# A change to a kernel

A Trainium2 kernel in Tile for eight cores. Each change is traced through the code before it is run; then its result is given, and at the end why.

## The inputs

From the reference program:

~~~python
D_MODEL = 1024
BATCH = 1
SEQ = 1024
DEPTH = 1
CHUNK = 64
N_MEM = 256
RMS_EPS = 1e-6
ATT_HEADS = 16
ATT_KV_HEADS = 2
ATT_HEAD_DIM = 64
ATT_GROUP = ATT_HEADS // ATT_KV_HEADS
ATT_DIM = ATT_HEADS * ATT_HEAD_DIM
KV_DIM = ATT_KV_HEADS * ATT_HEAD_DIM
ATT_WINDOW = 128
WIN_CHUNKS = ATT_WINDOW // CHUNK
BAND = WIN_CHUNKS * CHUNK
NEG_INF = -1e30
RWKV_HEAD = 64
RWKV_HEADS = D_MODEL // RWKV_HEAD
RWKV_DIM = RWKV_HEADS * RWKV_HEAD
LORA_W = 64
LORA_A = 64
LORA_G = 128
RWKV_SHIFT_SIZES = (RWKV_DIM, RWKV_DIM, RWKV_DIM, LORA_W, LORA_A, LORA_G)
RWKV_SHIFT_DIM = 3 * RWKV_DIM + LORA_W + LORA_A + LORA_G
GN_EPS = 64e-5
IN_SIZES = (ATT_DIM, KV_DIM, KV_DIM, RWKV_SHIFT_DIM, D_MODEL, D_MODEL)
D_IN = ATT_DIM + 2 * KV_DIM + RWKV_SHIFT_DIM + 2 * D_MODEL
X_HEADS = 4
X_HEAD_DIM = D_MODEL // X_HEADS
D_FF = 2816
kernel_name = 'hybrid_swa_sinks_rwkv7_macaron_block'
~~~

The reference program's inputs, by name, type and shape, before any split over the cores:

~~~text
x: bfloat16 [1, 1024, 1024]
mem: bfloat16 [1, 256, 1024]
ffn1_norm: bfloat16 [1, 1024]
ffn1_w_gate: bfloat16 [1, 1024, 2816]
ffn1_w_up: bfloat16 [1, 1024, 2816]
ffn1_w_down: bfloat16 [1, 2816, 1024]
mix_norm: bfloat16 [1, 1024]
w_in: bfloat16 [1, 1024, 6656]
attn_sinks: bfloat16 [1, 16]
rwkv_mu: bfloat16 [1, 3328]
rwkv_w0: bfloat16 [1, 1024]
rwkv_w2: bfloat16 [1, 64, 1024]
rwkv_a0: bfloat16 [1, 1024]
rwkv_a2: bfloat16 [1, 64, 1024]
rwkv_g2: bfloat16 [1, 128, 1024]
rwkv_k_k: bfloat16 [1, 1024]
rwkv_k_a: bfloat16 [1, 1024]
rwkv_r_k: bfloat16 [1, 16, 64]
rwkv_ln_w: bfloat16 [1, 1024]
rwkv_ln_b: bfloat16 [1, 1024]
w_out: bfloat16 [1, 1024, 1024]
cross_norm: bfloat16 [1, 1024]
mem_norm: bfloat16 [1, 1024]
w_cq: bfloat16 [1, 1024, 1024]
w_ckv: bfloat16 [1, 1024, 2048]
w_co: bfloat16 [1, 1024, 1024]
ffn2_norm: bfloat16 [1, 1024]
ffn2_w_gate: bfloat16 [1, 1024, 2816]
ffn2_w_up: bfloat16 [1, 1024, 2816]
ffn2_w_down: bfloat16 [1, 2816, 1024]
final_norm: bfloat16 [1024]
~~~

## The kernel

This version passes the check below. Parts that the changes do not touch are left out, as marked.

~~~python
import numpy as np
import concourse.bass as bass
from concourse import mybir
from concourse.replica_groups import get_cc_xor_peer_info
BF = mybir.dt.bfloat16
F32 = mybir.dt.float32
F16 = mybir.dt.float16
AF = mybir.ActivationFunctionType
OP = mybir.AluOpType
AX = mybir.AxisListType
GROUPS = [list(range(8))]
KAPPA = float(np.exp(-0.5))
LEVELS = [1, 2, 4, 8, 16, 32]
def input_shard_spec():
    C = ("core_a", "core_b", "hbm")
    return {
        "ffn1_w_gate": (None, None, "hbm"),
        "ffn1_w_up": (None, None, "hbm"),
        "ffn1_w_down": (None, "hbm", None),
        "ffn2_w_gate": (None, None, "hbm"),
        "ffn2_w_up": (None, None, "hbm"),
        "ffn2_w_down": (None, "hbm", None),
# ... lines 23 to 34 left out
def _consts():
    r = np.arange(128)
    P, S = r // 64, r % 64
    ident = np.eye(128)
    same = P[:, None] == P[None, :]
    strict = same & (S[:, None] < S[None, :])
    incl = same & (S[:, None] <= S[None, :])
    gmask = np.concatenate([strict, incl], axis=1)
# ... lines 43 to 80 left out
def kernel(tc, ins, outs):
# ... lines 82 to 84 left out
    pe, dv, act, pool, sp = nc.tensor, nc.vector, nc.scalar, nc.gpsimd, nc.sync
# ... lines 86 to 90 left out
    pid = sp.partition_id()
    def mm(o, l, r, start=True, stop=True, chk=False):
        return pe.matmul(o, l, r, start=start, stop=stop, skip_group_check=chk)
    def after(a, b):
        tc.add_manual_dep(a.ins, b.ins.name, mybir.DependencyInfo(mybir.DependencyClass.NoSync, mybir.DependencyReason.DATA), reason="order")
    with tc.sbuf_pool(name="const", bufs=1) as cp, \
# ... lines 97 to 101 left out
        x_bf = early.tile([128, 2, 1024], BF, name="x_bf")
# ... lines 103 to 105 left out
        cst = cp.tile([128, carr.shape[1]], BF, name="cst")
        rows1 = cp.tile([8, 128], BF, name="rows1")
        sp.dma_start(out=rows1[:], in_=ins["ffn1_norm"][0].rearrange("(a b) -> a b", b=128))
        sp.dma_start(out=cst[:, 0:coff["gmask"][0]], in_=c_dram[:, 0:coff["gmask"][0]])
        def C(k):
            o, n = coff[k]
            return cst[:, o:o + n]
        ident = C("ident")
        id16_t = cp.tile([128, 128], F16, name="id16")
        dv.tensor_copy(id16_t[:], ident)
        id16 = id16_t[:]
        rows = cp.tile([42, 128], BF, name="rows")
        RI = {}
        PCS = {"ffn1_norm": cp.tile([128, 8], F32, name="pcol1")}
        pcol = cp.tile([128, 42], F32, name="pcol")
        ompc = cp.tile([128, 42], F32, name="ompc")
        hcol = cp.tile([128, 5], F32, name="hcol")
        nhalf = cp.tile([128, 8], F32, name="nhalf")
# ... lines 124 to 147 left out
        def col(nm, i=0):
            return pcol[:, RI[nm] + i:RI[nm] + i + 1]
        def omc(nm, i=0):
            return ompc[:, RI[nm] + i:RI[nm] + i + 1]
        xf = wk.tile([128, 1024], F32, name="xf")
        def warm(ps, n, lhs, rhs):
            scr = ps.tile([128, 512], F32, tag="ps", name="warm")
            for _ in range(n):
                mm(scr[:, 0:rhs.shape[-1]], lhs, rhs)
        CH = [(0, 256), (256, 256), (512, 256), (768, 256), (1024, 256), (1280, 128)]
        small = []
        def ffn_weights(nm, eng, wp, gate=None):
            g, u = ins[nm + "_w_gate"][0], ins[nm + "_w_up"][0]
            gt, ut = [], []
            for i, (o, n_) in enumerate(CH):
                for w_, l_, t_ in ((g, gt, "g"), (u, ut, "u")):
                    a = wp.tile([128, 8, n_], BF, tag=f"{t_}{i}", name=f"{nm}{t_}{i}")
# ... lines 165 to 171 left out
        def ffn_down(nm, eng, wp, gate=None):
            d, dt_ = ins[nm + "_w_down"][0], []
            for i, (o, n_) in enumerate(CH):
                a = wp.tile([128, n_ // 128, 1024], BF, tag=f"d{i}", name=f"{nm}d{i}")
                if gate is not None:
                    pool.tensor_copy(a[0:1, 0, 0:1], gate[0:1, 0, 0:1])
                eng.dma_start(out=a[:], in_=d[o:o + n_, :].rearrange("(f p) d -> p f d", p=128))
                for _ in range(2):
                    if small:
                        eng.dma_start(**small.pop(0))
                dt_.append(a)
            return dt_
        last_pow, lcopy = [None], [None]
        def rstd_of(src, tagp, wk, follow=None):
            junk = wk.tile([128, 1024], BF, tag="junk", bufs=1, name="junk" + tagp)
            ss = wk.tile([128, 2], F32, tag="ss", bufs=2, name="ss" + tagp)
            for q in range(2):
                j_ = act.activation(junk[:, 512 * q:512 * q + 512], src[:, 512 * q:512 * q + 512], AF.Square, scale=1.0 / 32, accum_out=ss[:, q:q + 1])
                if follow is not None:
                    after(j_, follow)
            r = wk.tile([128, 1], F32, tag="rs", bufs=2, name="rs" + tagp)
            (pool if follow is None else dv).tensor_scalar(ss[:, 0:1], ss[:, 0:1], 1e-6, None, OP.add)
            act.activation(r[:], ss[:, 1:2], AF.Ln, bias=ss[:, 0:1])
            last_pow[0] = act.activation(r[:], r[:], AF.Exp, scale=-0.5)
            return r
        def norm_T(src, gain, dst, tagp, ps, wk, defer=False):
            r = rstd_of(src, tagp, wk)
            h = wk.tile([128, 1024], F16, tag="hrow", bufs=2, name="h" + tagp)
# ... lines 200 to 202 left out
            for q in range(2):
                pt = ps.tile([128, 4, 128], F16, tag="ps", name=f"pt{q}" + tagp)
# ... lines 205 to 214 left out
        pair_no = [0]
        def pair_send(dst, src):
            pair_no[0] += 1
            with tc.collective(replica_groups=GROUPS, shared_outs=[dst], sems=1, stream=f"pair{pair_no[0]}") as cc:
                (sm_,) = cc.sems
                for arm in tc.SwitchCoreId([mybir.EngineType.Pool], n=128):
                    peer = get_cc_xor_peer_info(arm.logical, 1)
                    cc.remote_dma(dst, src, remote_sem=sm_, pid=peer.peer_pid, routing_id=peer.peer_routing_id,
                                  dma_engine_mask=peer.peer_dma_mask)
                cc.wait_inc(sm_, bin(peer.peer_dma_mask).count("1"), acquire=[dst])
        def ffn(nm, hT, w, ps, wk, mid=None, mid_pe=None):
            lastm = None
            gt, ut, dt_ = w
            a = wk.tile([128, 11, 256], F16, tag="ffact", bufs=1, name="ffact" + nm)
            for i, (o, n_) in enumerate(CH):
                nf = n_ // 128
                pg = ps.tile([128, 2, 256], F32, tag="ps", name="pg")
                pu = ps.tile([128, 2, 256], F32, tag="ps", name="pu")
# ... lines 233 to 237 left out
                s = wk.tile([128, 2, 256], F16, tag="silu", bufs=2, name="silu")
# ... lines 239 to 241 left out
            pout = wk.tile([128, 1024], F16, tag="pout", bufs=1, name="pout" + nm)
            prcv = wk.tile([128, 1024], F16, tag="prcv", bufs=1, name="prcv" + nm)
            for t in (1, 0):
                pd = [ps.tile([128, 512], F32, tag="ps", name=f"pd{q}") for q in range(2)]
# ... lines 246 to 269 left out
        w2a2 = wm.tile([128, 128], BF, name="w2a2")
        small.append(dict(out=w2a2[0:64, :], in_=ins["rwkv_w2"][0]))
        small.append(dict(out=w2a2[64:128, :], in_=ins["rwkv_a2"][0]))
        g2 = wm.tile([128, 128], BF, name="g2")
        small.append(dict(out=g2[:], in_=ins["rwkv_g2"][0]))
        lnwb = wm.tile([128, 2, 128], BF, name="lnwb")
        small.append(dict(out=lnwb[:, 0, :], in_=ins["rwkv_ln_w"][0].partition_broadcast(128)))
        small.append(dict(out=lnwb[:, 1, :], in_=ins["rwkv_ln_b"][0].partition_broadcast(128)))
        skb = wm.tile([128, 1], BF, name="skb")
        for hh in range(2):
            small.append(dict(out=skb[64 * hh:64 * hh + 64, :], in_=ins["attn_sinks"][0, hh:hh + 1].partition_broadcast(64)))
        memt = early.tile([128, 2, 1024], BF, tag="xmem", name="memt")
# ... lines 282 to 287 left out
        wl = early.tile([128, 8, 512], BF, name="wl", bufs=1)
        sp.dma_start(out=wl[:, :, 0:256], in_=w_in[:, 4352:4608].rearrange("(kt p) f -> p kt f", p=128))
        sp.dma_start(out=wl[:, :, 256:512], in_=w_in[:, 1024:1280].rearrange("(kt p) f -> p kt f", p=128))
        wckv = early.tile([128, 8, 256], BF, name="wckv", bufs=1)
# ... lines 292 to 294 left out
        wz = wm.tile([128, 8, 384], F32, name="wz")[:].bitcast(BF)
        sel = wm.tile([128, 192], BF, name="sel")
        sp.dma_start(out=sel[:], in_=sel_dram[bass.ds(pid, 1), :, :].rearrange("a p f -> (a p) f"))
        ali = wm.tile([128, 256], F32, name="ali")
        sp.dma_start(out=ali[:], in_=ali_dram[bass.ds(pid, 1), :, :].rearrange("a p f -> (a p) f"))
        def load_wz(rcv, sect):
            for i in sect:
                base = (2304, 1280, 3328, 0, 4608, 5632)[i]
                o = 128 * (1, 0, 2, 3, 4, 5)[i]
                pool.tensor_copy(wz[0:1, 0, o:o + 1], rcv[0:1, 0:1])
                sp.dma_start(out=wz[:, :, o:o + 128],
                             in_=w_in[:, bass.ds(pid * 128 + base, 128)].rearrange("(kt p) f -> p kt f", p=128))
        hT_all = wm.tile([128, 2, 8, 256], F32, name="hT_all")[:].bitcast(F16).rearrange("p c r (k t) -> p c r k t", k=4)
        hT1 = wm.tile([128, 8, 128], F16, name="hT1")
        kvmem = wm.tile([128, 8, 512], F16, name="kvmem")
        ckv_my = wm.tile([128, 512], F16, name="ckv_my")
        u_all = wm.tile([128, 8, 258], F32, name="u_all")[:].bitcast(F16)
        u_my = wm.tile([128, 516], F16, name="u_my")
        pool.memset(u_my[:, 514:516], 0.0)
        def allgather(dst, src, pat="R p f -> S p R f", stream=None):
            with tc.collective(replica_groups=GROUPS, shared_outs=[dst], sems=1, stream=stream) as cc:
                (recv,) = cc.sems
                inc = cc.remote_dma_broadcast_einops(dst, src, remote_sem=recv, repeat=pat)
                cc.wait_inc(recv, inc, acquire=[dst])
        A1a = wm.tile([128, 8, 1024], BF, name="A1a")
        with tc.psum_pool(name="ps1", bufs=8) as ps:
            pr = ps.tile([128, 8], BF, tag="ps", name="pr1")
# ... lines 322 to 324 left out
            hTf = early.tile([128, 2, 8, 128], F16, tag="hTf", bufs=1, name="hTf1")
# ... lines 326 to 330 left out
            hmem = [early.tile([128, 1024], F16, name=f"hmem{a}") for a in range(2)]
            memT = early.tile([128, 8, 256], F16, tag="hTf", bufs=1, name="memT")
            def mid_pe(lact):
                pr = ps.tile([128, 42], BF, tag="ps", name="pr")
                pe.transpose(pr[:], rows[:], ident[0:42, 0:42])
                dv.tensor_copy(pcol[:], pr[:])
                dv.tensor_scalar(ompc[:], pcol[:], -1.0, 1.0, OP.mult, OP.add)
                o = RI["rwkv_w0"]
                dv.tensor_scalar(hcol[:, 0:4], pcol[:, o:o + 4], 0.5, None, OP.mult)
                dv.tensor_scalar(hcol[:, 4:5], hcol[:, 3:4], -1.0, 1.0, OP.mult, OP.add)
                for a in range(2):
                    r = rstd_of(memt[:, a, :], f"mm{a}", early, follow=lact)
                    lm = dv.tensor_scalar(hmem[a][:], memt[:, a, :], r[:], None, OP.mult)
                return lm
            def mem_T(a, m_=None):
                pt = ps.tile([128, 8, 128], F16, tag="ps", name=f"ptmm{a}")
                for k in range(8):
                    t_ = pe.transpose(pt[:, k, :], hmem[a][:, 128 * k:128 * k + 128], id16)
                    if m_ is not None and k == 0:
                        after(t_, m_)
                gc = pcol[:, RI["mem_norm"]:RI["mem_norm"] + 8]
                return dv.tensor_tensor(memT[:, :, 128 * a:128 * a + 128], pt[:], gc.unsqueeze(2).to_broadcast([128, 8, 128]), OP.mult)
# ... lines 353 to 356 left out
            with tc.collective(replica_groups=GROUPS, shared_outs=[hT_all], sems=2) as cc:
# ... lines 358 to 360 left out
                for c in range(2):
                    cc.wait_inc(cc.sems[c], inc, acquire=[hT_all[:, c]])
            after(act.preload_act_table_set("exp_and_others"), lcopy[0])
            pus = [ps.tile([128, 2, 128], F32, tag="ps", name=f"pul{i}") for i in range(2)]
# ... lines 365 to 370 left out
            for i in range(2):
                umx = early.tile([128, 128], F16, tag="umx", bufs=2, name="umx")
# ... lines 373 to 376 left out
            pm = ps.tile([128, 512], F32, tag="ps", name="pm")
# ... lines 378 to 387 left out
        wo_f = wm.tile([128, 8, 512], F32, name="wo_t")
        wo_t = wo_f[:].bitcast(BF)
        mT_my = wm.tile([128, 8, 128], F16, name="mT_my")
        mT = wm.tile([128, 8, 128], F16, name="mT")
        with tc.psum_pool(name="psf", bufs=2) as psf, tc.sbuf_pool(name="mix", bufs=1) as mx:
            _mix(tc, nc, mx, psf, mm, dict(
                C=C, ident=ident, id16=id16, hT_all=hT_all, u_all=u_all, wz=wz, col=col, omc=omc, w2a2=w2a2, g2=g2,
                lnwb=lnwb, skb=skb, sel=sel, ali=ali, mT_my=mT_my, A1a=A1a, ins=ins, after=after, hcol=hcol, cst=cst, wo_f=wo_f, wo_t=wo_t, nhalf=nhalf))
        with tc.collective(replica_groups=GROUPS, shared_outs=[mT[:]], sems=1) as cc:
            (recv,) = cc.sems
            inc = cc.remote_dma_broadcast_einops(mT[:], mT_my[:], remote_sem=recv, rearrange="R p S f -> S p R f")
            cc.wait_inc(recv, inc, acquire=[mT[:]])
        with tc.sbuf_pool(name="wpost", bufs=1) as wq_p:
            wo, wq = A1a, wo_t
# ... lines 402 to 405 left out
            fnw = wq_p.tile([128, 1024], BF, name="fnw")
            pool.dma_start(out=fnw[:], in_=ins["final_norm"][:].partition_broadcast(128))
            every = wo_t
            with tc.psum_pool(name="ps3", bufs=8) as ps:
                xw = wq_p.tile([128, 128], BF, name="xw")
                def proj(lhs, w, scale=None):
                    pd = [ps.tile([128, 512], F32, tag="ps", name="pj") for _ in range(2)]
                    for q in range(2):
                        for k in range(8):
                            mm(pd[q][:], lhs[:, k, :], w[:, k, 512 * q:512 * q + 512], start=k == 0, stop=k == 7)
                    for q in range(2):
                        dv.tensor_tensor(xf[:, 512 * q:512 * q + 512], pd[q][:], xf[:, 512 * q:512 * q + 512], OP.add)
                        if q == 0:
                            pool.tensor_copy(xw[:], xf[:, 0:128])
# ... lines 420 to 422 left out
                hc = wq_p.tile([128, 8, 128], F16, name="hc")
                rcr = norm_T(xf[:], "cross_norm", hc[:], "cr", ps, wq_p, defer=True)
                qT = wq_p.tile([128, 8, 128], F16, name="qT")
                for g in range(2):
                    pq = ps.tile([128, 4, 128], F32, tag="ps", name="pq")
# ... lines 428 to 431 left out
                pb = wq_p.tile([128, 4, 256], F16, name="pb")
                wtiles = qT[:, 4, :]
                for g in range(2):
                    pscore = ps.tile([128, 2, 256], F32, tag="ps", name="pscore")
# ... lines 436 to 439 left out
                    mxv = wq_p.tile([128, 2], F32, tag="mxv", bufs=2, name="mxv")
                    dv.tensor_reduce(mxv[:], pscore[:], AX.X, OP.max)
                    nm = wq_p.tile([128, 2], F32, tag="nm", bufs=2, name="nm")
                    dv.tensor_scalar(nm[:], mxv[:], rcr[:], -1.0, OP.mult, OP.mult)
                    sm = wq_p.tile([128, 2], F32, tag="sm", bufs=2, name="sm")
                    pe_ = wq_p.tile([128, 2, 256], F32, tag="pexp", bufs=2, name="pexp")
                    for hh in range(2):
                        act.activation(pe_[:, hh, :], pscore[:, hh, :], AF.Exp, bias=nm[:, hh:hh + 1], scale=rcr[:], accum_out=sm[:, hh:hh + 1])
                    rc = wq_p.tile([128, 2], F32, tag="rc", bufs=2, name="rc")
# ... lines 449 to 452 left out
                pT = wq_p.tile([128, 8, 128], F16, name="pT")
                ptp = ps.tile([128, 8, 128], F16, tag="ps", name="ptp")
# ... lines 455 to 457 left out
                oT = wq_p.tile([128, 8, 128], F16, name="oT")
                for g in range(2):
                    po = ps.tile([128, 4, 128], F32, tag="ps", name="po")
# ... lines 461 to 467 left out
                hT2 = wq_p.tile([128, 2, 8, 128], F16, tag="hT2", bufs=1, name="hTf2")
# ... lines 469 to 474 left out
                fin = wq_p.tile([128, 1024], BF, name="fin")
                NP = 4
# ... lines 477 to 481 left out
                evp = every.rearrange("p r f -> p (r f)").rearrange("p (i r f) -> p i r f", i=NP, r=8)
                with tc.collective(replica_groups=GROUPS, shared_outs=[every], sems=NP, stream="fin") as cc:
                    for arm in tc.SwitchCoreId([mybir.EngineType.Pool], n=128):
                        r_ = arm.logical % 8
                        if r_:
                            peer = get_cc_xor_peer_info(arm.logical, r_)
                            for i, q in enumerate(ps_):
                                cc.remote_dma(evp[:, i, r_, :], fin[:, q], remote_sem=cc.sems[i], pid=peer.peer_pid, routing_id=peer.peer_routing_id,
                                              dma_engine_mask=peer.peer_dma_mask)
                        else:
                            cc.wait_entry_barrier(synchronizes=[])
                            inc = sum(bin(get_cc_xor_peer_info(arm.logical + k, k).peer_dma_mask).count("1") for k in range(1, 8))
                            for i in range(NP):
                                cc.wait_inc(cc.sems[i], inc, acquire=[evp[:, i, :, :]])
                act.dma_start(out=o_v[:, 0, :], in_=fin[:])
                for i, q in enumerate(ps_):
                    (sp if i % 2 == 0 else act).dma_start(out=o_v[:, 1:8, q], in_=evp[:, i, 1:8, :])
def _mix(tc, nc, mx, psf, mm, E):
    pe, dv, act, pool, sp = nc.tensor, nc.vector, nc.scalar, nc.gpsimd, nc.sync
    id16, C, ident, hT_all, u_all, wz = E["id16"], E["C"], E["ident"], E["hT_all"], E["u_all"], E["wz"]
    col, omc, hcol, nhalf = E["col"], E["omc"], E["hcol"], E["nhalf"]
    def T(shape, dt, name, **kw):
        return mx.tile(shape, dt, name=name, **kw)
    ps_ = tc.psum_pool(name="ps2", bufs=4)
    psl = [ps_.__enter__()]
    def P1(shape, dt, name):
        return psl[0].tile(shape, dt, tag="ps", name=name)
    pse_ = tc.psum_pool(name="pse", bufs=2)
    pse = pse_.__enter__()
    def PE1(shape, dt, name):
        return pse.tile(shape, dt, tag="pe", name=name)
    def PF(shape, dt, name):
        return psf.tile(shape, dt, tag="pf", name=name)
    def bc(ap, shape):
        return ap.to_broadcast(shape)
    def idx(h, j):
        return (j // 4) * 8 + h * 4 + j % 4
    zer = T([128, 128], BF, "zer")
    pool.memset(zer[:], 0.0)
    smask = T([128, 512], F32, "smask")
    pool.memset(smask[:], 1.0)
    pool.memset(smask[:].rearrange("p (c t) -> p c t", t=64)[:, :, 0:1], 0.0)
    eP = T([128, 16, 65], BF, "eP")
    pool.memset(eP[:, :, 0:1], 1.0)
    A1f = E["A1a"][:].rearrange("p k f -> p (k f)")
    A1 = [A1f[:, 2048 * i:2048 * i + 2048].rearrange("p (i t) -> p i t", t=128) for i in range(4)]
    A1.append(A1[0])
    Qb = T([128, 16, 128], BF, "Qb")
    Tb = T([128, 16, 128], BF, "Tb")
    idb = bc(ident.unsqueeze(1), [128, 16, 128])
    pool.tensor_copy(Qb[:], idb)
    pool.tensor_copy(Tb[:], idb)
    kd = T([128, 64 + 1024], F16, "kd")
    pool.memset(kd[:, 0:64], 0.0)
    vTp = T([128, 64 + 1024], F16, "vTp")
    pool.memset(vTp[:, 0:64], 0.0)
    rksel = T([128, 2], BF, "rksel")
    dv.tensor_scalar(rksel[:], C("hsel"), col("r_k"), None, OP.mult)
    zrs, zks, zvs = (T([128, 1024], F16, nm) for nm in ("zrs", "zks", "zvs"))
    tha = T([128, 1024], F16, "tha")
    eN = T([128, 1024], BF, "eN")
    qT = T([128, 1024], F16, "qTa")
    PC = T([128, 16], F32, "PC")
    kf = T([128, 1024], F16, "kf")
    kk = T([128, 1024], F16, "kk")
    rkp = T([128, 1024], F16, "rkp")
    bon = T([128, 8, 2], F32, "bon")
    AR = T([128, 8, 2, 128], BF, "AR")
    Bt = T([128, 1024], BF, "Bt")
    Kt = T([128, 1024], BF, "Kt")
    Vt, Vc = (T([128, 8, 128], F16, nm) for nm in ("Vt", "Vc"))
    Btk, Ktk = (T([128, 8, 128], BF, nm) for nm in ("Btk", "Ktk"))
    XF = T([128, 16, 128], BF, "XF")
    GB = T([128, 16, 128], BF, "GB")
    GK = T([128, 16, 2, 128], BF, "GK")
    Lm = T([128, 16, 128], BF, "Lm")
    lastc = T([128, 3], F32, "lastc")
    def proj_mm(zp, i, g, ks=range(8)):
        for k in ks:
            mm(zp[:], wz[:, k, 128 * i:128 * i + 128], hT_all[:, k // 4, 4 * g:4 * g + 4, k % 4, :], start=k == 0, stop=k == 7)
    def proj_z(i, nm, zs, g, zp=None):
        o = 512 * g
        if zp is None:
            zp = PE1([128, 512], F32, "zp")
            proj_mm(zp, i, g)
        z1 = T([128, 512], F16, "z1", bufs=3, tag="z1")
        z_ = act.activation(z1[:], zp[:], AF.Copy, scale=omc(nm))
        if g == 0:
            dv.tensor_copy(lastc[:, i:i + 1], zp[:, 511:512])
            dv.tensor_copy(zs[:, 0:1], z1[:, 0:1])
        else:
            dv.scalar_tensor_tensor(zs[:, o:o + 1], lastc[:, i:i + 1], col(nm), z1[:, 0:1], OP.mult, OP.add)
        d_ = dv.scalar_tensor_tensor(zs[:, o + 1:o + 512], zp[:, 0:511], col(nm), z1[:, 1:512], OP.mult, OP.add)
        return z_, d_
    uv = u_all[:, :, 0:512].rearrange("p r (i t) -> p r i t", i=4)
    def lora_in(i, g):
        return uv[:, 4 * g:4 * g + 4, i, :]
    hv = "p (j a t) -> p j a t"
    def warm(n, lhs):
        scr = PF([128, 512], F32, "warm")
        for _ in range(n):
            mm(scr[0:lhs.shape[-1], :], lhs, E["cst"][0:lhs.shape[0], 0:512])
    def feat_mm(g):
        zps = [PE1([128, 512], F32, "zp") for _ in range(2)]
        for ks in (range(4), range(4, 8)):
            for i in (1, 0):
                proj_mm(zps[i], i, g, ks)
        return zps
    def half_features(g, zps):
# ... lines 591 to 596 left out
        _, zd = proj_z(1, "mu_k", zks, g, zps[1])
# ... lines 598 to 601 left out
        z_, _ = proj_z(0, "mu_r", zrs, g, zps[0])
# ... lines 603 to 622 left out
        if g == 0:
            E["after"](act.activation(qT[:, 0:512], zq[:], AF.Copy), pc_act)
        pst = P1([128, 4, 2], F32, "pst")
        for j in range(4):
            mm(pst[:, j, :], sq[:, 128 * j:128 * j + 128], C("hsel"))
# ... lines 628 to 632 left out
        dv.tensor_copy(nb[:], ni[:])
        pn = P1([8, 128], BF, "pn")
        pe.transpose(pn[:], nb[:], ident)
        nT = T([8, 128], BF, "nT", bufs=2, tag="nT")
        dv.tensor_copy(nT[:], pn[:])
        px = P1([128, 4, 128], F32, "px")
        for j in range(4):
            mm(px[:, j, :], C("esel")[0:8, 128 * j:128 * j + 128], nT[:])
        km = T([128, 512], F16, "km", bufs=6, tag="e")
        dv.tensor_scalar(km[:], tha[:, o], hcol[:, 3:4], hcol[:, 4:5], OP.mult, OP.add)
        dv.tensor_tensor(kf[:, o], zks[:, o], km[:], OP.mult)
        ap1 = T([128, 512], F16, "ap1", bufs=6, tag="e")
        dv.tensor_scalar(ap1[:], tha[:, o], 1.0, None, OP.add)
        x1 = T([128, 512], F16, "x1", bufs=6, tag="e")
        dv.tensor_tensor(x1[:], kk[:, o], ap1[:], OP.mult)
        x2 = T([128, 512], BF, "x2", bufs=6, tag="e")
        dv.tensor_tensor(x2[:], x1[:], eN[:, o], OP.mult)
        e4 = eP[:, cg, :].rearrange("p (j a) t -> p j a t", a=2)
        dv.tensor_tensor(AR[:, jg, 0, :].rearrange("p j (a t) -> p j a t", a=2), kk[:, o].rearrange(hv, a=2, t=64), e4[:, :, :, 0:64], OP.mult)
        dv.tensor_tensor(Bt[:, o], x2[:], px[:].rearrange("p a b -> p (a b)"), OP.mult)
        dv.tensor_tensor(AR[:, jg, 1, :].rearrange("p j (a t) -> p j a t", a=2), zrs[:, o].rearrange(hv, a=2, t=64), e4[:, :, :, 1:65], OP.mult)
        dv.tensor_tensor(Kt[:, o], kf[:, o], eN[:, o], OP.mult)
        pool.tensor_tensor(rkp[:, o], zrs[:, o], kf[:, o], OP.mult)
        return pc_act
    def half_tokens(g):
        jg = slice(4 * g, 4 * g + 4)
        proj_z(2, "mu_v", zvs, g)
        pt = PE1([128, 4, 128], F32, "ptc")
        for j in range(4):
            t = 512 * g + 128 * j
            mm(pt[:, j, :], zvs[:, t:t + 128], C("cen"))
        act.activation(Vc[:, jg, :], pt[:], AF.Copy)
        pt = PE1([128, 4, 128], BF, "ptA")
        for j in range(4):
            pe.transpose(pt[:, j, :], AR[:, 4 * g + j, 0, :], ident)
        for h in range(2):
            act.activation(XF[:, 8 * g + 4 * h:8 * g + 4 * h + 4, 64:128], pt[:, :, 64 * h:64 * h + 64], AF.Copy)
        for src, dst in ((Bt, Btk), (Kt, Ktk)):
            pt = PE1([128, 4, 128], BF, "ptr")
            for j in range(4):
                t = 512 * g + 128 * j
                pe.transpose(pt[:, j, :], src[:, t:t + 128], ident)
            act.activation(dst[:, jg, :], pt[:], AF.Copy)
    def gram(g):
        for h in range(2):
            hr = slice(64 * h, 64 * h + 64)
            p_ = P1([128, 4, 128], F32, "pL")
            for j in range(4 * g, 4 * g + 4):
                mm(p_[:, j % 4, :], AR[hr, j, 0, :], Bt[hr, 128 * j:128 * j + 128])
            act.activation(Lm[:, 8 * g + 4 * h:8 * g + 4 * h + 4, :], p_[:], AF.Copy)
        for h in range(2):
            hr = slice(64 * h, 64 * h + 64)
            p_ = P1([128, 4, 128], F32, "pgram")
            for j in range(4 * g, 4 * g + 4):
                mm(p_[:, j % 4, :], Bt[hr, 128 * j:128 * j + 128], AR[hr, j, 1, :])
            dv.tensor_tensor(GB[:, 8 * g + 4 * h:8 * g + 4 * h + 4, :], p_[:], bc(C("gmask")[:, 128:256].unsqueeze(1), [128, 4, 128]), OP.mult)
        for h in range(2):
            hr = slice(64 * h, 64 * h + 64)
            for j in range(4 * g, 4 * g + 4, 2):
                p_ = (P1 if g == 0 else PE1)([128, 2, 256], F32, "pgramk")
                for jj in range(2):
                    rh = AR[hr, j + jj, :, :].rearrange("p a b -> p (a b)")
                    mm(p_[:, jj, :], Kt[hr, 128 * (j + jj):128 * (j + jj) + 128], rh)
                dst = GK[:, idx(h, j):idx(h, j) + 2].rearrange("p i a t -> p i (a t)")
                act.activation(dst, p_[:], AF.Copy)
                pool.tensor_tensor(dst, dst, bc(C("gmask").unsqueeze(1), [128, 2, 256]), OP.mult)
    def half(t, g, b, w):
        v = t[:, 8 * g:8 * g + 8, :].rearrange("p m (n w b) -> p (m n) w b", w=2, b=b)
        return v[:, :, w, :]
    def half1(t, i, b, w):
        v = t[:, i, :].rearrange("p (n w b) -> p n w b", w=2, b=b)
        return v[:, :, w, :]
    def lvmask(li):
        return C("lv")[:, 64 * li:64 * li + 64]
    def inv_first(g):
        gs = slice(8 * g, 8 * g + 8)
        tq = T([128, 8, 64], BF, "tq", bufs=6, tag="e")
        pa = P1([128, 8, 64], F32, "pa")
        for m in range(8):
            mm(pa[:, m, :], Lm[:, 8 * g + m, :], ident.rearrange("p (n w) -> p n w", w=2)[:, :, 1])
        dv.tensor_tensor(tq[:], pa[:], bc(lvmask(0).unsqueeze(1), [128, 8, 64]), OP.mult)
        dst = Qb[:, gs, :].rearrange("p m (n w) -> p m n w", w=2)[:, :, :, 1]
        dv.tensor_tensor(dst, tq[:], bc(ident.rearrange("p (n w) -> p n w", w=2)[:, :, 1].unsqueeze(1), [128, 8, 64]), OP.add)
        tt = T([128, 8, 64], BF, "tt", bufs=6, tag="e")
        dv.tensor_tensor(tt[:], Lm[:, gs, :].rearrange("p m (n w) -> p m n w", w=2)[:, :, :, 0], bc(C("l1t").unsqueeze(1), [128, 8, 64]), OP.mult)
        dv.tensor_tensor(Tb[:, gs, :].rearrange("p m (n w) -> p m n w", w=2)[:, :, :, 0], tt[:],
                         bc(ident.rearrange("p (n w) -> p n w", w=2)[:, :, 0].unsqueeze(1), [128, 8, 64]), OP.add)
    def inv_level(li, g):
        b = LEVELS[li]
        a1 = A1[li - 1]
        pa = P1([128, 8, 64], F32, "pa")
        for m in range(8):
            i = 8 * g + m
            mm(pa[:, m, :].rearrange("p (n b) -> p n b", b=b), Lm[:, i, :], half1(Qb, i, b, 1))
        dv.tensor_tensor(a1[:, 8 * g:8 * g + 8, :].rearrange("p m (n w b) -> p m n w b", w=2, b=b)[:, :, :, 1, :],
                         pa[:].rearrange("p m (n b) -> p m n b", b=b),
                         bc(lvmask(li).rearrange("p (n b) -> p n b", b=b).unsqueeze(1), [128, 8, 64 // b, b]), OP.mult)
        pq = P1([128, 8, 64], F32, "pdq")
        q2 = half(Qb, g, b, 1)
        mm(pq[:].rearrange("p m (n b) -> p (m n) b", b=b), ident, q2, start=True, stop=True, chk=True)
        for m in range(8):
            i = 8 * g + m
            mm(pq[:, m, :].rearrange("p (n b) -> p n b", b=b), Tb[:, i, :], half1(a1, i, b, 1), start=False, stop=True, chk=True)
        if b != 32:
            pt_ = P1([128, 8, 64], F32, "pdt")
            for m in range(8):
                i = 8 * g + m
                mm(pt_[:, m, :].rearrange("p (n b) -> p n b", b=b), a1[:, i, :], half1(Tb, i, b, 0))
            t2 = half(Tb, g, b, 0)
            dv.tensor_tensor(t2, pt_[:].rearrange("p m (n b) -> p (m n) b", b=b), t2, OP.add)
        act.activation(q2, pq[:].rearrange("p m (n b) -> p (m n) b", b=b), AF.Copy)
    def inv_all(g):
        inv_first(g)
        for li in range(1, len(LEVELS)):
            inv_level(li, g)
# ... lines 748 to 759 left out
    for g in range(2):
        kp = PF([128, 512], F32, "kp")
        mm(kp[:], E["sel"][:, 0:128], uv[:, 4 * g:4 * g + 4, 2, :])
        act.activation(kd[:, 64 + 512 * g:576 + 512 * g], kp[:], AF.Copy)
    pool.tensor_copy(vTp[:, 64:].rearrange("p (r t) -> p r t", t=128), uv[:, :, 3, :])
    for g in range(1, 2):
        zp = PF([128, 512], F32, "zq")
        proj_mm(zp, 3, g)
        act.activation(qT[:, 512 * g:512 * g + 512], zp[:], AF.Copy)
    vA = T([128, 2, 8, 64], F16, "vA")
    for al in range(2):
        pv = PF([128, 8, 64], F32, "pv")
        for j in range(8):
            s = 128 * j + 64 * al
            mm(pv[:, j, :], vTp[:, s:s + 128], E["sel"][:, 128:192])
        act.activation(vA[:, al, :, :], pv[:], AF.Copy)
    wf = E["wo_f"][:].rearrange("p a b -> p (a b)")
    hf = wf.bitcast(F16)
    sc = wf[:, 0:2048].rearrange("p (c k) -> p c k", k=128)
    mxs = T([128, 16], F32, "mxs")
    nmx = T([128, 16], F32, "nmx")
    sums = T([128, 16], F32, "sums")
    esk = T([128, 16], F32, "esk")
    den = T([128, 16], F32, "den")
    rden = T([128, 16], F32, "rden")
    skf = T([128, 1], F32, "skf")
    dv.tensor_copy(skf[:], E["skb"][:])
    prb = hf[:, 4096:6144].rearrange("p (c k) -> p c k", k=128)
    PT = hf[:, 6144:8192].rearrange("p (c k) -> p c k", k=128)
    oa = T([128, 8, 128], F16, "oa")
    for h4 in range(4):
            p_ = PF([128, 4, 128], F32, "pss")
            for h in range(2):
                hr = slice(64 * h, 64 * h + 64)
                for cc in range(4):
                    c = 4 * h4 + cc
                    mm(p_[hr, cc, :], qT[hr, 64 * c:64 * c + 64], kd[hr, 64 * c:64 * c + 128])
            if h4 == 0:
                dv.scalar_tensor_tensor(sc[:, 0, :], p_[:, 0, :], 0.125, E["ali"][:, 128:256], OP.mult, OP.add)
                dv.scalar_tensor_tensor(sc[:, 1:4, :], p_[:, 1:4, :], 0.125, bc(E["ali"][:, 0:128].unsqueeze(1), [128, 3, 128]), OP.mult, OP.add)
            else:
                dv.scalar_tensor_tensor(sc[:, 4 * h4:4 * h4 + 4, :], p_[:], 0.125, bc(E["ali"][:, 0:128].unsqueeze(1), [128, 4, 128]), OP.mult, OP.add)
    pre1 = T([128, 8, 128], F16, "pre1")
    pre2 = T([128, 8, 128], F16, "pre2")
    t1 = pre2
    for g in range(2):
        jg = slice(4 * g, 4 * g + 4)
        pt = PF([128, 4, 128], F16, "ptv")
        for j in range(4):
            t = 512 * g + 128 * j
            pe.transpose(pt[:, j, :], zvs[:, t:t + 128], id16)
        act.activation(Vt[:, jg, :], pt[:], AF.Copy)
        pst2 = PF([128, 4, 2], F32, "pst2")
        for j in range(4):
# ... lines 814 to 818 left out
    for g in range(2):
        o = slice(512 * g, 512 * g + 512)
        u1 = lora_in(1, g)
        tanhs.append(act.activation(sgu[:, o].rearrange("p (r t) -> p r t", r=4), u1, AF.Tanh, scale=0.5))
        E["after"](tanhs[-1], lpc)
        dv.tensor_scalar(sgu[:, o], sgu[:, o], 0.5, 0.5, OP.mult, OP.add)
    gts = T([128, 8, 256], F16, "gts")
    for j in range(0, 8, 2):
        pg = PE1([128, 2, 256], F32, "pgate")
        for jj in range(2):
            for k in range(8):
                mm(pg[:, jj, :], hT_all[:, k // 4, j + jj, k % 4, :], wz[:, k, 512:768], start=k == 0, stop=k == 7)
        tanhs.append(act.activation(gts[:, j:j + 2, :], pg[:], AF.Tanh, scale=0.5))
        dv.tensor_scalar(gts[:, j:j + 2, :], gts[:, j:j + 2, :], 0.5, 0.5, OP.mult, OP.add)
    gg = T([128, 8, 128], F16, "gg")
    for g in range(2):
        o = slice(512 * g, 512 * g + 512)
        pg = PE1([128, 4, 128], F32, "pg2")
        for j in range(4):
            mm(pg[:, j, :], sgu[:, 512 * g + 128 * j:512 * g + 128 * j + 128], E["g2"][:])
        dv.tensor_tensor(gg[:, 4 * g:4 * g + 4, :], pg[:], gts[:, 4 * g:4 * g + 4, 128:256], OP.mult)
    for g in range(2):
        jg = slice(4 * g, 4 * g + 4)
        lw = bc(E["lnwb"][:, 0, :].unsqueeze(1), [128, 4, 128])
        lb = bc(E["lnwb"][:, 1, :].unsqueeze(1), [128, 4, 128])
        pool.tensor_tensor(pre1[:, jg, :], gg[:, jg, :], lw, OP.mult)
        t1g = t1[:, jg, :]
        pool.tensor_tensor(t1g.rearrange("p a (b c) -> p a b c", b=2), Vt[:, jg, :].rearrange("p a (b c) -> p a b c", b=2),
                           bc(bon[:, jg, :].unsqueeze(3), [128, 4, 2, 64]), OP.mult)
        pool.tensor_tensor(t1g, t1g, lb, OP.add)
        pool.tensor_tensor(t1g, t1g, gg[:, jg, :], OP.mult)
    pse_.__exit__(None, None, None)
    ps_.__exit__(None, None, None)
    psy_ = tc.psum_pool(name="psy", bufs=1)
    psy = psy_.__enter__()
    psc_ = tc.psum_pool(name="psc", bufs=1)
    psc = psc_.__enter__()
    ps_ = tc.psum_pool(name="ps2b", bufs=3)
    psl[0] = ps_.__enter__()
    Yp = [psy.tile([128, 8, 64], F32, name=f"Y{h}") for h in range(2)]
    for t_ in Yp:
        mm(t_[:].rearrange("p a b -> p (a b)"), zer[:], bc(C("gmask").unsqueeze(1), [128, 2, 256]), start=True, stop=True, chk=True)
    wzf = wz.rearrange("p k f -> p (k f)")
    ZW = wzf[:, 0:2048].rearrange("p (i t) -> p i t", t=128)
    GT = wzf[:, 2048:4096].rearrange("p (a j t) -> p a j t", a=2, t=128)
    HP = wzf[:, 4096:6144].bitcast(F32).rearrange("p (a j t) -> p a j t", a=2, t=64)
    uf = u_all.rearrange("p r k -> p (r k)")
    Qp = uf[:, 0:1024].bitcast(BF)
    yn = uf[:, 1024:2048].rearrange("p (j h v) -> p j h v", h=2, v=64)
    yqs = [uf[:, 2048 + 1024 * g:3072 + 1024 * g].bitcast(F32).rearrange("p (h j v) -> p h j v", h=2, v=64) for g in range(2)]
    StA = T([128, 17, 64], BF, "StA")
    def gm(i, bk, ar):
        return GK[:, i, ar, :] if bk else GB[:, i, :]
    def operators(g):
        pf = P1([128, 8, 64], F32, "pf")
        for h in range(2):
            for j4 in range(4):
                j = 4 * g + j4
                mm(pf[:, 4 * h + j4, :], gm(idx(h, j), 1, 0), Vc[:, j, 64 * h:64 * h + 64])
        act.activation(XF[:, 8 * g:8 * g + 8, 0:64], pf[:], AF.Copy)
        for h in range(2):
            pz = P1([128, 4, 128], F32, "pz")
            for j4 in range(4):
                i = 8 * g + 4 * h + j4
                mm(pz[:, j4, :], Qb[:, i, :], XF[:, i, :])
            if h == 0:
                act.activation(ZW[:, 8 * g + 4 * h:8 * g + 4 * h + 4, :], pz[:], AF.Copy)
            else:
                dv.tensor_copy(ZW[:, 8 * g + 4 * h:8 * g + 4 * h + 4, :], pz[:])
        for p in range(2):
            pr = slice(64 * p, 64 * p + 64)
            pg = P1([128, 4, 128], F32, "pG")
            mm(pg[:], ident, bc(ident.unsqueeze(1), [128, 4, 128]), start=True, stop=True, chk=True)
            ph = P1([128, 4, 64], F32, "pH")
            for j4 in range(4):
                j = 4 * g + j4
                for h in range(2):
                    hc = slice(64 * h, 64 * h + 64)
                    mm(pg[hc, j4, hc], ZW[pr, idx(h, j), 64:128], Btk[pr, j, hc], start=False, stop=True, chk=True)
                    mm(ph[hc, j4, :], Btk[pr, j, hc], ZW[pr, idx(h, j), 0:64], start=True, stop=False, chk=True)
                    mm(ph[hc, j4, :], Ktk[pr, j, hc], Vc[pr, j, hc], start=False, stop=True, chk=True)
            lastg = act.activation(GT[:, p, 4 * g:4 * g + 4, :], pg[:], AF.Copy)
            pcb = PC[:].rearrange("q (j p) -> q p j", p=2)[:, p, 4 * g:4 * g + 4]
            dv.tensor_tensor(HP[:, p, 4 * g:4 * g + 4, :], ph[:], bc(pcb.unsqueeze(2), [128, 4, 64]), OP.mult)
        pq = P1([128, 4, 128], F32, "pqp")
        for h in range(2):
            for j4 in range(4):
                i = 8 * g + 4 * h + j4
                mm(pq[64 * h:64 * h + 64, j4, :], ZW[:, i, 64:128], gm(i, 0, 1))
        dv.tensor_tensor(Qp[:, 512 * g:512 * g + 512].rearrange("p (j t) -> p j t", t=128),
                         pq[:], AR[:, 4 * g:4 * g + 4, 1, :], OP.add)
        for h in range(2):
            for j4 in range(4):
                j = 4 * g + j4
                i = idx(h, j)
                mm(Yp[h][:, j, :], gm(i, 0, 1), ZW[:, i, 0:64], start=False, stop=True, chk=True)
                mm(Yp[h][:, j, :], gm(i, 1, 1), Vc[:, j, 64 * h:64 * h + 64], start=False, stop=True, chk=True)
        return lastg
    pch = psc.tile([128, 8, 64], F32, name="pch")
    def chain(g, c0=None, c1=None):
        for c in range(8 * g if c0 is None else c0, 8 * g + 8 if c1 is None else c1):
            j, p = c // 2, c % 2
            if c == 0:
                dv.tensor_copy(StA[:, 1, :], HP[:, 0, 0, :])
                continue
            if c < 15:
                pc_ = pch[:, c % 8, :]
                mm(pc_, GT[:, p, j, :], StA[:, c, :])
                dv.scalar_tensor_tensor(StA[:, c + 1, :], pc_, PC[:, c:c + 1], HP[:, p, j, :], OP.mult, OP.add)
            for h in range(2):
                hr = slice(64 * h, 64 * h + 64)
                mm(Yp[h][64 * p:64 * p + 64, j, :], Qp[hr, 64 * c:64 * c + 64], StA[hr, c, :], start=False, stop=True, chk=True)
    vs = T([128, 2, 8], F32, "vs")
    rs = T([128, 2, 8], F32, "rsy")
    eps = T([128, 1], F32, "eps")
    pool.memset(eps[:], 64e-5)
    def gn(g):
        jg = slice(4 * g, 4 * g + 4)
        yq = yqs[g]
        for h in range(2):
            act.activation(yq[:, h], Yp[h][:, jg, :], AF.Square, scale=0.125)
            dv.tensor_reduce(vs[:, h, jg], yq[:, h], AX.X, OP.add)
        act.activation(vs[:, :, jg], vs[:, :, jg], AF.Ln, bias=eps[:])
        act.activation(rs[:, :, jg], vs[:, :, jg], AF.Exp, scale=-0.5)
        for h in range(2):
            dv.tensor_tensor(yn[:, jg, h, :], Yp[h][:, jg, :], bc(rs[:, h, jg].unsqueeze(2), [128, 4, 64]), OP.mult)
        yn2 = yn[:, jg].rearrange("p a b c -> p a (b c)")
        dv.tensor_tensor(yn2, yn2, pre1[:, jg, :], OP.mult)
        dv.tensor_tensor(yn2, yn2, pre2[:, jg, :], OP.add)
        pt = P1([128, 4, 128], F16, "ptM")
        for j in range(4):
            pe.transpose(pt[:, j, :], yn2[:, j, :], id16)
        if g == 0:
            dv.tensor_copy(E["mT_my"][:, jg, :], pt[:])
        else:
            act.activation(E["mT_my"][:, jg, :], pt[:], AF.Copy)
    operators(0)
    chain(0)
    lastg = operators(1)
    for g in range(2):
        cg = slice(8 * g, 8 * g + 8)
        dv.tensor_reduce(mxs[:, cg], sc[:, cg, :], AX.X, OP.max)
        dv.tensor_scalar(nmx[:, cg], mxs[:, cg], skf[:], -1.0, OP.max, OP.mult)
        for c in range(8 * g, 8 * g + 8):
            act.activation(prb[:, c, :], sc[:, c, :], AF.Exp, bias=nmx[:, c:c + 1], accum_out=sums[:, c:c + 1])
        exps.append(act.activation(esk[:, cg], nmx[:, cg], AF.Exp, bias=skf[:]))
        dv.tensor_tensor(den[:, cg], sums[:, cg], esk[:, cg], OP.add)
        dv.reciprocal(rden[:, cg], den[:, cg])
        pool.tensor_tensor(prb[:, cg, :], prb[:, cg, :], bc(rden[:, cg].unsqueeze(2), [128, 8, 128]), OP.mult)
        pt = PF([128, 8, 128], F16, "ptP")
        for c in range(8):
            pe.transpose(pt[:, c, :], prb[:, 8 * g + c, :], id16)
        act.activation(PT[:, cg, :], pt[:], AF.Copy)
        po = PF([128, 4, 2, 64], F32, "poa")
        for j in range(4):
            for p in range(2):
                c = 2 * (4 * g + j) + p
                for h in range(2):
                    mm(po[64 * p:64 * p + 64, j, h, :], PT[:, c, 64 * h:64 * h + 64], vA[:, 1 if p else 0, 4 * g + j, :])
        act.activation(oa[:, 4 * g:4 * g + 4, :], po[:].rearrange("p a b c -> p a (b c)"), AF.Copy)
    for g in range(2):
# ... lines 980 to 996 left out
~~~

## The check

Each version is built for the chip and then run in the instruction-level simulator with its race detector on. The run must end, and the outputs must be finite and agree with the reference within bounds. A version can fail by a data race, a semaphore race, a deadlock, NaN or inf, wrong values, a read of memory that it has not written, or a refusal by the build. The simulator fills memory that was never written with NaN and refuses most reads of bytes that still belong to an earlier tile. Tile gives a tile its slot at its first write; tiles of one tag take their slots in the order in which the code first writes them, while other ready work may be reordered; a deadlock over slots is found when the kernel is built.

## Change 1, to the kernel above

~~~diff
--- before.py
+++ after.py
@@ -674,28 +674,31 @@
                 pe.transpose(pt[:, j, :], src[:, t:t + 128], ident)
             act.activation(dst[:, jg, :], pt[:], AF.Copy)
     def gram(g):
+        gm_ = C("gmask")
+        js = range(4 * g, 4 * g + 4)
+        H = [slice(0, 64), slice(64, 128)]
+        pl = [P1([128, 4, 128], F32, "pL") for _ in H]
+        for j in js:
+            for h, hr in enumerate(H):
+                mm(pl[h][:, j % 4, :], AR[hr, j, 0, :], Bt[hr, 128 * j:128 * j + 128])
         for h in range(2):
-            hr = slice(64 * h, 64 * h + 64)
-            p_ = P1([128, 4, 128], F32, "pL")
-            for j in range(4 * g, 4 * g + 4):
-                mm(p_[:, j % 4, :], AR[hr, j, 0, :], Bt[hr, 128 * j:128 * j + 128])
-            act.activation(Lm[:, 8 * g + 4 * h:8 * g + 4 * h + 4, :], p_[:], AF.Copy)
+            act.activation(Lm[:, 8 * g + 4 * h:8 * g + 4 * h + 4, :], pl[h][:], AF.Copy)
+        pb_ = [P1([128, 4, 128], F32, "pgram") for _ in H]
+        for j in js:
+            for h, hr in enumerate(H):
+                mm(pb_[h][:, j % 4, :], Bt[hr, 128 * j:128 * j + 128], AR[hr, j, 1, :])
         for h in range(2):
-            hr = slice(64 * h, 64 * h + 64)
-            p_ = P1([128, 4, 128], F32, "pgram")
-            for j in range(4 * g, 4 * g + 4):
-                mm(p_[:, j % 4, :], Bt[hr, 128 * j:128 * j + 128], AR[hr, j, 1, :])
-            dv.tensor_tensor(GB[:, 8 * g + 4 * h:8 * g + 4 * h + 4, :], p_[:], bc(C("gmask")[:, 128:256].unsqueeze(1), [128, 4, 128]), OP.mult)
-        for h in range(2):
-            hr = slice(64 * h, 64 * h + 64)
-            for j in range(4 * g, 4 * g + 4, 2):
-                p_ = (P1 if g == 0 else PE1)([128, 2, 256], F32, "pgramk")
-                for jj in range(2):
+            dv.tensor_tensor(GB[:, 8 * g + 4 * h:8 * g + 4 * h + 4, :], pb_[h][:], bc(gm_[:, 128:256].unsqueeze(1), [128, 4, 128]), OP.mult)
+        for j in js[::2]:
+            pk = [(P1 if g == 0 else PE1)([128, 2, 256], F32, "pgramk") for _ in H]
+            for jj in range(2):
+                for h, hr in enumerate(H):
                     rh = AR[hr, j + jj, :, :].rearrange("p a b -> p (a b)")
-                    mm(p_[:, jj, :], Kt[hr, 128 * (j + jj):128 * (j + jj) + 128], rh)
+                    mm(pk[h][:, jj, :], Kt[hr, 128 * (j + jj):128 * (j + jj) + 128], rh)
+            for h in range(2):
                 dst = GK[:, idx(h, j):idx(h, j) + 2].rearrange("p i a t -> p i (a t)")
-                act.activation(dst, p_[:], AF.Copy)
-                pool.tensor_tensor(dst, dst, bc(C("gmask").unsqueeze(1), [128, 2, 256]), OP.mult)
+                act.activation(dst, pk[h][:], AF.Copy)
+                pool.tensor_tensor(dst, dst, bc(gm_.unsqueeze(1), [128, 2, 256]), OP.mult)
     def half(t, g, b, w):
         v = t[:, 8 * g:8 * g + 8, :].rearrange("p m (n w b) -> p (m n) w b", w=2, b=b)
         return v[:, :, w, :]
@@ -789,10 +792,10 @@
     oa = T([128, 8, 128], F16, "oa")
     for h4 in range(4):
             p_ = PF([128, 4, 128], F32, "pss")
-            for h in range(2):
-                hr = slice(64 * h, 64 * h + 64)
-                for cc in range(4):
-                    c = 4 * h4 + cc
+            for cc in range(4):
+                c = 4 * h4 + cc
+                for h in range(2):
+                    hr = slice(64 * h, 64 * h + 64)
                     mm(p_[hr, cc, :], qT[hr, 64 * c:64 * c + 64], kd[hr, 64 * c:64 * c + 128])
             if h4 == 0:
                 dv.scalar_tensor_tensor(sc[:, 0, :], p_[:, 0, :], 0.125, E["ali"][:, 128:256], OP.mult, OP.add)
@@ -885,24 +888,33 @@
                 act.activation(ZW[:, 8 * g + 4 * h:8 * g + 4 * h + 4, :], pz[:], AF.Copy)
             else:
                 dv.tensor_copy(ZW[:, 8 * g + 4 * h:8 * g + 4 * h + 4, :], pz[:])
-        for p in range(2):
-            pr = slice(64 * p, 64 * p + 64)
-            pg = P1([128, 4, 128], F32, "pG")
+        pgs = [P1([128, 4, 128], F32, "pG") for _ in range(2)]
+        for pg in pgs:
             mm(pg[:], ident, bc(ident.unsqueeze(1), [128, 4, 128]), start=True, stop=True, chk=True)
-            ph = P1([128, 4, 64], F32, "pH")
-            for j4 in range(4):
-                j = 4 * g + j4
-                for h in range(2):
-                    hc = slice(64 * h, 64 * h + 64)
-                    mm(pg[hc, j4, hc], ZW[pr, idx(h, j), 64:128], Btk[pr, j, hc], start=False, stop=True, chk=True)
-                    mm(ph[hc, j4, :], Btk[pr, j, hc], ZW[pr, idx(h, j), 0:64], start=True, stop=False, chk=True)
-                    mm(ph[hc, j4, :], Ktk[pr, j, hc], Vc[pr, j, hc], start=False, stop=True, chk=True)
-            lastg = act.activation(GT[:, p, 4 * g:4 * g + 4, :], pg[:], AF.Copy)
-            pcb = PC[:].rearrange("q (j p) -> q p j", p=2)[:, p, 4 * g:4 * g + 4]
-            dv.tensor_tensor(HP[:, p, 4 * g:4 * g + 4, :], ph[:], bc(pcb.unsqueeze(2), [128, 4, 64]), OP.mult)
+        ph = P1([128, 2, 4, 64], F32, "pH")
+        for j4 in range(4):
+            j = 4 * g + j4
+            for h in range(2):
+                hc = slice(64 * h, 64 * h + 64)
+                for p in range(2):
+                    pr = slice(64 * p, 64 * p + 64)
+                    mm(pgs[p][hc, j4, hc], ZW[pr, idx(h, j), 64:128], Btk[pr, j, hc], start=False, stop=True, chk=True)
+        lastg = act.activation(GT[:, 0, 4 * g:4 * g + 4, :], pgs[0][:], AF.Copy)
+        lastg = act.activation(GT[:, 1, 4 * g:4 * g + 4, :], pgs[1][:], AF.Copy)
+        for j4 in range(4):
+            j = 4 * g + j4
+            for h in range(2):
+                hc = slice(64 * h, 64 * h + 64)
+                for i_ in range(2):
+                    for p in range(2):
+                        pr = slice(64 * p, 64 * p + 64)
+                        l_, r_ = ((Btk[pr, j, hc], ZW[pr, idx(h, j), 0:64]), (Ktk[pr, j, hc], Vc[pr, j, hc]))[i_]
+                        mm(ph[hc, p, j4, :], l_, r_, start=i_ == 0, stop=i_ == 1, chk=True)
+        pcb = PC[:].rearrange("q (j p) -> q p j", p=2)[:, :, 4 * g:4 * g + 4]
+        dv.tensor_tensor(HP[:, :, 4 * g:4 * g + 4, :], ph[:], bc(pcb.unsqueeze(3), [128, 2, 4, 64]), OP.mult)
         pq = P1([128, 4, 128], F32, "pqp")
-        for h in range(2):
-            for j4 in range(4):
+        for j4 in range(4):
+            for h in range(2):
                 i = 8 * g + 4 * h + j4
                 mm(pq[64 * h:64 * h + 64, j4, :], ZW[:, i, 64:128], gm(i, 0, 1))
         dv.tensor_tensor(Qp[:, 512 * g:512 * g + 512].rearrange("p (j t) -> p j t", t=128),
~~~

### Trace

1. The hunks, in the diff's order.
 - `gram`, first part: pairs `pl` (tag "ps", pool ps2, 4 bufs), matmuls interleaved over h, then two copies to `Lm`.
 - `gram`, second part: the same for `pb_`, evacuated to `GB`.
 - `gram`, third part: pairs `pk` from P1 (g=0) or PE1 (g=1, tag "pe", 2 bufs), evacuated to `GK`.
 - `pss` loop: order of h and cc exchanged, same bank, same indices.
 - `operators`: two `pG` tiles up front, one `pH` of [128,2,4,64] F32 in place of two of [128,4,64], the p loop made innermost, one `HP` write.
 - `pqp` loop: order of h and j4 exchanged.

2. Slots in `gram`. `P1([128, 4, 128], F32, "pL")` is 512 fp32 = 2 KiB, one bank. First writes go pl[0], pl[1] at j=4g, then pb_[0], pb_[1]: four slots of four. For g=0, the first pk pair needs pl's slots again. Does anything hold them? The only readers are the two `act.activation(Lm...)` copies, which depend on matmuls already issued. The second pk pair takes pb_'s slots, freed by the two `dv.tensor_tensor(GB...)`. For g=1, PE1 has two slots: pair j=4 fills both, pair j=6 waits for the ACT copies of pair j=4. Those copies need only the finished pairs, so there is no cycle.

3. Indices in `gram`. `js = range(4 * g, 4 * g + 4)`, and `js[::2]` is range(0,4,2) or range(4,8,2), as before. For g=1, h=1, j=6: the destination is `idx(1, 6)` = 8+4+2 = 14 and 15, as in the old code. `gm_` is the old `C("gmask")`, 256 wide; its half 128:256 masks GB. The name does not hide the later function `gm`.

4. Do the interleaved matmuls of `gram` meet in a bank? h=0 uses rows 0-63 and h=1 rows 64-127, so neighbours are different row tiles and may overlap. They write pl[0] and pl[1], separate one-bank tiles; pb_ and pk likewise. Within a bank only one row tile writes. Every matmul is a complete group with default start and stop, so a cleared bit harms no later addition. The suspicion fails on the separate banks.

5. `pss`. `mm(p_[hr, cc, :], qT[hr, ...], kd[hr, ...])`: for h=0 output partitions 0-63, h=1 output 64-127, in one bank. Neighbours differ in row tile, but the quadrants are 0,1 against 2,3. The Trainium skill, on PSUM, measures collisions per bank × quadrant, and its measured two-row-tile error is for one bank × quadrant. Each is a single-matmul group, and a start clears only the quadrants written. Values stay the same.

6. `operators`, slots. Pool ps2b has 3 bufs. After the pz tiles, pgs[0] and pgs[1] get their first writes from the identity matmuls, and ph is the third. pz slots are freed by the ZW copies, which need no later tile. `pqp` then waits for the GT copy of pgs[0], which needs only the pG matmuls already issued. No deadlock.

7. `pG` accumulation. The identity matmul with start=True writes all 512 columns on all four quadrants and sets the bits there. The later matmuls use start=False. Between these, the only new start in the same bank would come from pgs[p]'s own tile, and there is none. For p=0 and p=1 the banks differ, so adjacent row tiles do not share one. Sums come out as before, and both GT copies follow all their matmuls by data dependency.

8. `pH` size and the HP operation. 2·4·64 = 512 fp32 = 2048 bytes, exactly one bank; both p halves now share it. `pcb` is [128,2,4] and `unsqueeze(3)` to [128,2,4,64] matches ph and `HP[:, :, 4g:4g+4, :]`. One input is PSUM and the others SBUF, legal on VectorE. PC[c=2j+p] matches the old per-p slice.

9. `pH` accumulation, run by hand for g=0, j4=0, h=0, hc = partitions 0-63. The new call is `mm(ph[hc, p, j4, :], l_, r_, start=i_ == 0, stop=i_ == 1, chk=True)` with i_ outside p:
 - i_=0, p=0: start=True, columns 0-63 written with Btk·ZW for chunk 0, bits set.
 - i_=0, p=1: start=True, columns 256-319 written with Btk·ZW for chunk 1.
 - i_=1, p=0: start=False, columns 0-63, Ktk·Vc.
 - i_=1, p=1: start=False, columns 256-319, Ktk·Vc.
 Does the second start disturb the first group? The Trainium skill states that a first_mm clears the bits of the whole 2 KiB bank on the quadrants it writes. Both outputs lie in the same bank and quadrants 0 and 1. So the second start clears the bits of columns 0-63, and the third matmul finds them clear and overwrites. Columns 0-63 end as Ktk·Vc alone. The fourth finds its bits set and adds correctly.

10. A middle and the last trip. j4=2, h=1: partitions 64-127, p=0 at columns 128-191, p=1 at 384-447; p=1's start again clears p=0's bits before its second matmul. j4=3, h=1, columns 192-255 against 448-511: the same. In the old code each start was followed at once by its own start=False matmul and p=1 had a separate tile, so no open group was cut. `chk=True` is passed as `skip_group_check`, so the group check named there is skipped.

11. Effect. Every even chunk's HP lacks Btkᵀ·Z0. Z0 comes from `Qb` times `XF[..., 0:64]`, that is from the masked GK times Vc, which is nonzero in general. The data overwritten was finite, so no NaN arises. `dv.tensor_copy(StA[:, 1, :], HP[:, 0, 0, :])` starts the chain from the wrong state, and c=2, 4, ..., 14 each add another wrong HP. StA enters Yp through Qp, then yn, mT_my and the output.

12. A second question on the same lines: p=0 reads rows 0-63 and p=1 rows 64-127, adjacent, into one bank × quadrant. The Trainium skill says different row tiles may not access one bank at the same time, and Tile gives two TensorE writes queue order only. On the chip this can collide. Whether the race detector reports it for two instructions of one queue is not shown.

13. `pqp`. ZW's full 128 rows are used, outputs differ by quadrant pair, each a single group; the reorder changes no value.

14. Weighing. `half_features` is partly left out, but the verdict does not need it. The overwritten partial sum of step 9 occurs on every schedule in program order; the row-tile conflict of step 12 depends on overlap and on what the detector models. The forecast is finite but wrong values, with a PSUM bank conflict as the next likeliest report.

Verdict before the run: it gives wrong values (chance of passing: 4 in 100).

### Result

The version failed with a data race.

~~~text
concourse.bass_interp.WorkerRaceCondition: Worker process crashed during simulation: 1 (exit code 1), 2 (exit code 1), 3 (exit code 1), 4 (exit code 1), 5 (exit code 1), 6 (exit code 1), 7 (exit code 1), 8 (exit code 1)
Worker 1 raised bass_rust.PsumBankConflict: PSUM bank conflict (core 0): PE WRITE(pH_1877) and the earlier PE WRITE(pH_1877) both use PSUM bank 6, partitions 0-31, and nothing orders them: the earlier instruction is PE instruction #1966 and engine PE is only synchronized with PE instructions through #1906. PSUM collision: two Tensor Engine matmuls from different row tiles (stationary operands at SBUF partitions 0 and 64, tiling mode 64x64) write the same PSUM bank quadrant (partitions 0-63 and 0-63) without ordering. The PE array runs different row tiles of one tiling mode concurrently; on trn [cut]
Prior Instruction I-1896 :  PE Matmult out=[dt.float32@pH_1877_set:[[512, 64], [1, 64]]] in=[dt.bfloat16@wz_222_set:[[6144, 64], [1, 64]], dt.bfloat16@Btk_951_set:[[1024, 64], [1, 64]]] start_tensor_calc=True stop_tensor_calc=False tile_size=(64, 64) tile_position=(0, 0) ldweights=False  layer=timed_kernel
Current Instruction I-1897 :  PE Matmult out=[dt.float32@pH_1877_set+256:[[512, 64], [1, 64]]] in=[dt.bfloat16@wz_222_set+393216:[[6144, 64], [1, 64]], dt.bfloat16@Btk_951_set+65536:[[1024, 64], [1, 64]]] start_tensor_calc=True stop_tensor_calc=False tile_size=(64, 64) tile_position=(64, 0) ldweights=False  layer=timed_kernel
Prior Instruction Traceback:
File "kernel.py", line 393, in kernel
_mix(tc, nc, mx, psf, mm, dict(
File "kernel.py", line 967, in _mix
operators(0)
File "kernel.py", line 912, in operators
mm(ph[hc, p, j4, :], l_, r_, start=i_ == 0, stop=i_ == 1, chk=True)
File "kernel.py", lin
~~~

## Trying a fix

Step 12 found this: I-1896 (p=0, tile_position (0, 0), offset 0) and I-1897 (p=1, (64, 0), offset +256) write `pH_1877` in bank 6. Separate `pH` tiles keep row tiles apart, preserve the inner p loop, and also stop step 9's start from clearing an open group's bits.

~~~diff
--- before.py
+++ after.py
@@ -892,5 +892,5 @@
         for pg in pgs:
             mm(pg[:], ident, bc(ident.unsqueeze(1), [128, 4, 128]), start=True, stop=True, chk=True)
-        ph = P1([128, 2, 4, 64], F32, "pH")
+        phs = [P1([128, 4, 64], F32, "pH") for _ in range(2)]
         for j4 in range(4):
             j = 4 * g + j4
@@ -910,7 +910,8 @@
                         pr = slice(64 * p, 64 * p + 64)
                         l_, r_ = ((Btk[pr, j, hc], ZW[pr, idx(h, j), 0:64]), (Ktk[pr, j, hc], Vc[pr, j, hc]))[i_]
-                        mm(ph[hc, p, j4, :], l_, r_, start=i_ == 0, stop=i_ == 1, chk=True)
-        pcb = PC[:].rearrange("q (j p) -> q p j", p=2)[:, :, 4 * g:4 * g + 4]
-        dv.tensor_tensor(HP[:, :, 4 * g:4 * g + 4, :], ph[:], bc(pcb.unsqueeze(3), [128, 2, 4, 64]), OP.mult)
+                        mm(phs[p][hc, j4, :], l_, r_, start=i_ == 0, stop=i_ == 1, chk=True)
+        for p in range(2):
+            pcb = PC[:].rearrange("q (j p) -> q p j", p=2)[:, p, 4 * g:4 * g + 4]
+            dv.tensor_tensor(HP[:, p, 4 * g:4 * g + 4, :], phs[p][:], bc(pcb.unsqueeze(2), [128, 4, 64]), OP.mult)
         pq = P1([128, 4, 128], F32, "pqp")
         for j4 in range(4):
~~~

Each `pH` bank now receives one row tile, and a start meets no open group in its own bank. The new risk is slots: two `pG` and two `pH` tiles share three. The second `pH` can wait for the `GT` copy of `pgs[0]`, which stands earlier and needs only finished `pG` matmuls, so no cycle forms. The remaining exchanges use separate banks or quadrants. A pass is likely; a later hidden conflict is the main doubt. Chance of passing: 90 in 100.

The patched version passed the check.

The pass confirms that separate `pH` tiles clear the report and that two `pG` and two `pH` tiles fit three slots; the patched version was not run on a chip. The patch cures the fault and keeps the inner p loop. It gives up the shared `pH` tile and the single `HP` write, and the second `pH` waits for a slot. No run tested step 9's lost sum or any other hunk alone.

## Why change 1 failed

The deciding rule, in the message and in the Trainium skill on PSUM: two row tiles of one tiling mode may not write one bank × quadrant unordered. Tile leaves the two writes queue order only.

A chip would be harmed too: the skill measured error 1004 from 4 fp32 columns up, and here there are 64. This kernel was not run on one.

In the passing kernel p was the outer loop with its own `ph` tile per p.

The trace in hindsight. Step 12 held the real cause but stopped at "Whether the race detector reports it for two instructions of one queue is not shown". Step 14 then treated the conflict as depending on overlap and ranked it below wrong values. The printed code gives successive calls with row starts 0 and 64, one bank and the same quadrants, and the check runs a race detector. The conflict is raised at the second matmul, before outputs are compared.

Step 9's fault is separate and follows from the skill's zero-region rule. Its wrong values were not seen, since the simulation stopped first. The patched version lacks it: with a `pH` bank per p, each start is followed in that bank by its own start=False matmul.

To carry over. When matmuls from different row halves write one PSUM tile, in whatever loop order, check bank × quadrant for any two from different row tiles that nothing but the queue orders. Within one tiling mode queue order does not protect these, and the checker stops at the pair before any wrong sum is compared.
